# A change to a kernel

A Trainium2 kernel in Tile. Each change is traced through the code before it is run; then its result is given, and at the end why.

## The inputs

From the reference program:

~~~python
D_MODEL = 1024
BATCH = 1
SEQ = 2048
DEPTH = 1
D_MIX = 2 * D_MODEL
A_HEADS = 16
A_HEAD_DIM = 64
A_WIDTH = A_HEADS * A_HEAD_DIM
A_ROT_DIM = A_HEAD_DIM // 4
DILATED_PATTERNS = ((128, 1), (512, 4), (2048, 16))
MLA_HEADS = 8
MLA_Q_RANK = 256
MLA_KV_RANK = 128
MLA_NOPE_DIM = 64
MLA_ROPE_DIM = 32
MLA_V_DIM = 64
MLA_WIDTH = MLA_HEADS * MLA_V_DIM
N_MEM = 256
MEM_HEADS = 4
MEM_HEAD_DIM = 128
MEM_WIDTH = MEM_HEADS * MEM_HEAD_DIM
ROPE_THETA = 500000.0
Q_BLOCK = 128
NORM_EPS = 1e-5
NEG_INF = -1e30
DEEPNORM_ALPHA = (2 * DEPTH) ** 0.25
DEEPNORM_BETA = (8 * DEPTH) ** -0.25
IN_SPLITS = (A_WIDTH, A_WIDTH, A_WIDTH, A_WIDTH,
             MLA_Q_RANK, MLA_KV_RANK, MLA_ROPE_DIM, MLA_WIDTH,
             MEM_WIDTH, MEM_WIDTH)
D_IN = sum(IN_SPLITS)
kernel_name = "hymba_dilated_mla_memory_deepnorm"
_first_inputs = setup_inputs
_narrow_inputs = setup_inputs
~~~

The reference program's inputs, by name, type and shape:

~~~text
x: float32 [1, 2048, 1024]
mem: float32 [1, 256, 1024]
positions: int32 [1, 2048]
g_emb: float32 [1024]
b_emb: float32 [1024]
w_in: float32 [1, 1024, 6048]
g_cq: float32 [1, 256]
g_ckv: float32 [1, 128]
w_uq: float32 [1, 256, 768]
w_ukv: float32 [1, 128, 1024]
w_mem_kv: float32 [1, 1024, 1024]
g_out_a: float32 [1, 1024]
g_out_b: float32 [1, 512]
g_out_m: float32 [1, 512]
w_out: float32 [1, 2048, 1024]
g_post: float32 [1, 1024]
b_post: float32 [1, 1024]
~~~

## The kernel

This version passes the check below. Parts that the changes do not touch are left out, as marked.

~~~python
import math
from collections import deque
from contextlib import ExitStack
import concourse.bass as bass
import concourse.tile as tile
from concourse import mybir
from concourse.masks import make_identity
from concourse._compat import with_exitstack
F32 = mybir.dt.float32
F32R = mybir.dt.float32r
F16 = mybir.dt.float16
BF16 = mybir.dt.bfloat16
# ... lines 13 to 15 left out
AX = mybir.AxisListType
PSUM = bass.MemoryType.PSUM
DRAM = bass.MemoryType.DRAM
S, D, P = 2048, 1024, 128
NT, NCH, NQ = S // P, D // P, S // 512
AH, AE = 16, 64
BH, BR = 8, 32
# ... lines 23 to 31 left out
def R(ap):
    return ap.bitcast(F32R)
# ... lines 34 to 36 left out
def two_pi_parts():
    import numpy as np
    parts, rest = [], 2.0 * math.pi
    for bits in (8, 8, 8):
        e = math.floor(math.log2(rest))
        q = 2.0 ** (e - bits + 1)
        v = math.floor(rest / q) * q
        parts.append(v)
        rest -= v
    parts.append(float(np.float32(rest)))
    return parts
@with_exitstack
def tile_layer(ctx: ExitStack, tc: tile.TileContext, x, mem, pos, invf, sgn, g_embT, b_embT, g_emb, b_emb, w_in,
               g_cqT, g_ckvT, w_uq, w_ukv, w_mkv, g_outT, w_out, g_post, b_post, out):
    nc = tc.nc
    dram = ctx.enter_context(tc.tile_pool(name="dram", bufs=1, space=DRAM))
# ... lines 53 to 59 stand in the diff
    def bank(kind, dt=F32):
        pool, width = banks[kind]
        return pool.tile([P, (512 if dt == F32 else 1024) * width], dt, tag=kind, name="ps_" + kind)
    def ps_mm():
        return bank("mm")
    def ps_x(dt=F32):
        return bank("x", dt)
    def ps_o():
        return bank("o")
    def in_order(*more):
        return tc.manual_schedule(engines={mybir.EngineType.PE, *more})
    def scratch(name, shape, dt=F32):
        return dram.tile(shape, dt, name=name)
    qh_n = scratch("qh_n", [AH, AE, S])
# ... lines 74 to 78 left out
    va_d = scratch("va_d", [AH // 2, S + WRAP, 258], F16)
# ... lines 80 to 87 left out
    mqh_d = scratch("mqh_d", [BH, 96, S])
    mql_d = scratch("mql_d", [BH, 96, S])
    mkh_d = scratch("mkh_d", [BH, 64, S])
    mkl_d = scratch("mkl_d", [BH, 64, S])
    krh_d = scratch("krh_d", [32, S])
    krl_d = scratch("krl_d", [32, S])
    vb_d = scratch("vb_d", [BH // 2, S, 258], F16)
    un_b = scratch("un_b", [1, BH * 64], BF16)
    ob_d = scratch("ob_d", [S, BH * 64])
# ... lines 97 to 103 left out
    ident_h = cpool.tile([P, P], F16, name="ident_h")
# ... lines 105 to 111 left out
    def rsqrt(pool, dst, var, tag, bufs=2):
        shp = list(var.shape)
        sd = pool.tile(shp, F32, tag=tag + "a", bufs=bufs, name="rs_sd")
        nc.scalar.activation(sd, var, AF.Sqrt, bias=eps_t, scale=1.0)
        y0 = pool.tile(shp, F32, tag=tag + "b", bufs=bufs, name="rs_y0")
        nc.vector.reciprocal(y0, sd)
        t0 = pool.tile(shp, F32, tag=tag + "a", bufs=bufs, name="rs_t0")
        nc.vector.tensor_tensor(out=t0, in0=y0, in1=y0, op=ALU.mult)
        t1 = pool.tile(shp, F32, tag=tag + "c", bufs=bufs, name="rs_t1")
        nc.vector.scalar_tensor_tensor(out=t1, in0=var, scalar=EPS, in1=t0, op0=ALU.add, op1=ALU.mult)
# ... lines 122 to 124 left out
    def mm3(ps, chunks, between=None):
# ... lines 126 to 145 left out
    def paced(idle, rate):
        calls = [0]
        def between():
            calls[0] += 1
            k = calls[0] - idle
            if k > 0:
                for _ in range(int(k * rate) - int((k - 1) * rate)):
                    step()
# ... lines 154 to 167 left out
    def value_block(vpool, chunks, vnat, unscale_row, dst, vt_bufs=1, both=False):
# ... lines 169 to 192 left out
        def turn(half, src, o):
            def go():
# ... lines 195 to 198 left out
                vo, pv = vnat[:, half * 8:half * 8 + 8, :, o:o + 64], pt[:].rearrange("p (t h e) -> p t h e", t=8, h=2)
# ... lines 200 to 209 left out
    early = ExitStack()
    sets, msets, vsets = [None, None], [None, None], [None, None]
    with ExitStack() as p1:
        psum(p1, mm=(3, 1), x=(3, 1), o=(2, 1))
        wpool = p1.enter_context(tc.tile_pool(name="w1", bufs=2, reuse_waits="tile"))
        gz = p1.enter_context(tc.tile_pool(name="gz", bufs=2, reuse_waits="tile"))
# ... lines 216 to 224 left out
        def norm_in(p0, g):
# ... lines 226 to 240 left out
            for c in range(0, NCH, 2):
# ... lines 242 to 246 left out
                for k in range(2):
                    nc.scalar.activation(hf[:, k, :], pt[:, 256 * k:256 * k + 256], AF.Identity, bias=bT[:, c + k:c + k + 1],
                                         scale=gT[:, c + k:c + k + 1])
# ... lines 250 to 254 left out
        def project(w, n, between=None):
# ... lines 256 to 260 left out
        class Sink:
            def __init__(self, is_q, d8):
                self.is_q, self.d8 = is_q, d8
                self.hr = sk.tile([P, S], F32, tag="st_hr", name="st_hr")
                self.lr = sl.tile([P, S], F32, tag="st_lr", name="st_lr") if is_q else None
# ... lines 266 to 289 left out
        def tables():
            with tc.tile_pool(name="tg", bufs=1, reuse_waits="tile", side="right") as p0:
# ... lines 292 to 296 left out
                pf = p0.tile([P, 384], F32, name="pf")
# ... lines 298 to 301 left out
                for which, turn in ((0, 0.25), (1, 0.0)):
# ... lines 303 to 306 left out
                    k2 = p0.tile([P, 384], F32, tag="tk", bufs=2, name="k2")
# ... lines 308 to 349 left out
        with tc.tile_pool(name="sk", bufs=2, reuse_waits="tile", side="right") as sk:
            with tc.tile_pool(name="p0", bufs=1, side="right") as p0:
# ... lines 352 to 367 left out
            with tc.tile_pool(name="ro", bufs=1, reuse_waits="tile", side="right") as ro:
                rotary(False)
                with tc.tile_pool(name="sl", bufs=2, reuse_waits="tile", side="right") as sl:
# ... lines 371 to 383 left out
        with tc.tile_pool(name="va", bufs=2, reuse_waits="tile", side="right") as va:
# ... lines 385 to 404 left out
        with tc.tile_pool(name="gm", bufs=2, reuse_waits="tile", side="right") as gm:
# ... lines 406 to 418 left out
            def maxima(pair):
# ... lines 420 to 423 left out
                mc = gm.tile([P, 96], F32, tag="d1m", name="d1m")
# ... lines 425 to 465 left out
        def memory_kv(p0):
# ... lines 467 to 473 left out
            def turn_mem(c):
# ... lines 475 to 478 left out
                pv = pt[:].rearrange("p (k s) -> p k s", k=2)
                nc.scalar.copy(R(memh[:, c:c + 2, :]), pv)
                nc.vector.tensor_tensor(out=R(meml[:, c:c + 2, :]), in0=pv, in1=memh[:, c:c + 2, :], op=ALU.subtract)
            def finish(b, ps):
                t = p0.tile([P, 2, 256], F32, tag="mkv", bufs=2, name="mkv")
                if b < MH:
                    nc.scalar.copy(R(t[:, 0, :]), ps[:, 0:256])
                    nc.vector.tensor_tensor(out=R(t[:, 1, :]), in0=ps[:, 0:256], in1=t[:, 0, :], op=ALU.subtract)
                    nc.sync.dma_start(out=mkv_d[b], in_=t)
                    return
                vt = p0.tile([P, 256], F32, tag="mvt", bufs=2, name="mvt")
                nc.scalar.copy(vt, ps[:, 0:256])
                def turn():
                    pt = ps_x()
                    for i in range(2):
                        nc.tensor.transpose(pt[:, i * P:(i + 1) * P], vt[:, i * P:(i + 1) * P], ident)
                    pv = pt[:, 0:256].rearrange("p (k e) -> p k e", k=2)
                    nc.scalar.copy(R(t[:, :, 0:P]), pv)
                    nc.vector.tensor_tensor(out=R(t[:, :, P:2 * P]), in0=pv, in1=t[:, :, 0:P], op=ALU.subtract)
                    nc.sync.dma_start(out=mkv_d[b], in_=t)
                fill.insert(2, turn)
            def block(b):
                got = {}
# ... lines 502 to 510 left out
                            nc.tensor.matmul(got["ps"][:, 0:256], R(a[:, c, :]), R(m[:, c, :]), start=(c == 0 and j == 0),
                                             stop=(c == NCH - 1 and j == 2))
# ... lines 513 to 519 left out
            for i, (_, parts) in enumerate(blocks):
                if i + 2 < len(blocks):
                    weigh, last = blocks[i + 2][0], parts[3]
# ... lines 523 to 525 left out
        with tc.tile_pool(name="pm", bufs=2, reuse_waits="tile", side="right") as pm:
# ... lines 527 to 530 left out
            for h in range(AH):
                ph = slice(8 * h, 8 * h + 8)
# ... lines 533 to 548 left out
        with tc.tile_pool(name="ma", bufs=2, reuse_waits="tile", side="right") as ma:
            scale = P ** -0.5
            def memory_chunk(h, n, kk, mv, qh, ql):
                pth = ma.tile([P, 2, 512], F32, tag="pth", name="pth")
                ptl = ma.tile([P, 2, 512], F32, tag="ptl", name="ptl")
                rd = ma.tile([P, 4], F32, tag="mrd", name="mrd")
                om = ma.tile([P, 4, P], F32, tag="om", name="om")
                prs = {}
                def scores(i):
                    qs = slice(i * P, (i + 1) * P)
                    sc = ps_x()
                    mm3(sc[:, 0:256], [(qh[:, qs], ql[:, qs], kk[:, 0, :], kk[:, 1, :])])
                    nm = ma.tile([P, 2], F32, tag="mnm", bufs=4, name="mnm")
                    nc.vector.tensor_reduce(out=nm[:, 0:1], in_=sc[:, 0:256], axis=AX.X, op=ALU.max)
                    nc.vector.tensor_scalar(out=nm[:, 1:2], in0=nm[:, 0:1], scalar1=-scale, scalar2=None, op0=ALU.mult)
                    pr = ma.tile([P, 256], F32, tag="mpr", bufs=4, name="mpr")
                    den = ma.tile([P, 1], F32, tag="mdn", bufs=4, name="mdn")
                    nc.scalar.activation(pr, sc[:, 0:256], AF.Exp, bias=nm[:, 1:2], scale=scale, accum_out=den)
                    nc.vector.reciprocal(rd[:, i:i + 1], den)
                    prs[i] = pr
                def turn(i):
# ... lines 570 to 573 left out
                    pv = pt[:, 0:256].rearrange("p (k q) -> p k q", k=2)
                    nc.scalar.copy(R(pth[:, :, qs]), pv)
                    nc.vector.tensor_tensor(out=R(ptl[:, :, qs]), in0=pv, in1=pth[:, :, qs], op=ALU.subtract)
                def values(i):
                    qs = slice(i * P, (i + 1) * P)
                    po = ps_o()
                    for k in range(2):
                        nc.tensor.matmul(po[:, 0:256], R(pth[:, k, qs]), R(mv[:, k, :]), start=(k == 0), stop=False)
                        nc.tensor.matmul(po[:, 0:128], R(ptl[:, k, qs]), R(mv[:, k, 0:P]), start=False, stop=(k == 1))
                    t = ma.tile([P, P], F32, tag="omt", name="omt")
                    nc.scalar.activation(t, po[:, 128:256], AF.Copy, scale=rd[:, i:i + 1])
                    nc.vector.scalar_tensor_tensor(out=om[:, i, :], in0=po[:, 0:128], scalar=rd[:, i:i + 1], in1=t,
                                                   op0=ALU.mult, op1=ALU.add)
                    if i == 3:
                        nc.sync.dma_start(out=om_d[n * 512:(n + 1) * 512, h * P:(h + 1) * P].rearrange("(i p) e -> p i e", p=P), in_=om)
# ... lines 589 to 596 left out
            for h in range(MH):
# ... lines 598 to 602 left out
                for n in range(NQ):
                    ps = project(w, n, two_steps)
                    qh = ma.tile([P, 512], F32, tag="mqh", bufs=3, name="mqh")
                    ql = ma.tile([P, 512], F32, tag="mql", bufs=3, name="mql")
# ... lines 607 to 611 left out
        with tc.tile_pool(name="cl", bufs=2, reuse_waits="tile", side="right") as cl:
# ... lines 613 to 669 left out
        with tc.tile_pool(name="kr", bufs=2, reuse_waits="tile", side="right") as cl:
# ... lines 671 to 673 left out
            for n in range(NQ):
# ... lines 675 to 683 left out
                t2 = cl.tile([32, 512], F32, tag="k2", bufs=1, name="k2")
# ... lines 685 to 687 left out
                kh = cl.tile([32, 512], F32, tag="k4", bufs=1, name="kh")
                nc.scalar.copy(R(kh[:]), t3)
                kl = cl.tile([32, 512], F32, tag="k5", bufs=1, name="kl")
# ... lines 691 to 719 left out
        if True:
            with tc.tile_pool(name="up", bufs=2, side="right", reuse_waits="tile") as up:
# ... lines 722 to 742 left out
                def up_chunk(n):
# ... lines 744 to 761 left out
                    def up_kv(b):
                        ps = ps_x()
# ... lines 764 to 770 left out
                    def rope(which):
# ... lines 772 to 775 left out
                        for first, other, op, r0 in ((pa, pb, ALU.subtract, 64), (pb, pa, ALU.add, 80)):
                            t1 = up.tile([P, 512], F32, tag="u1", bufs=1, name="u1")
                            nc.vector.tensor_tensor(out=t1, in0=first, in1=tb[:, 0, :], op=ALU.mult)
                            t2 = up.tile([P, 512], F32, tag="ul", name="u2")
                            nc.vector.tensor_tensor(out=t2, in0=other, in1=tb[:, 1, :], op=ALU.mult)
                            nc.gpsimd.tensor_tensor(out=t1, in0=t1, in1=t2, op=op)
                            split_store(t1[:], mqh_d[:, r0:r0 + 16, c], mql_d[:, r0:r0 + 16, c], nc.gpsimd)
                    def values(b):
                        ps = up_kv(4 + b)
                        vh = up.tile([P, 512], F16, tag="vh", bufs=1, name="vh")
                        nc.scalar.activation(vh, ps, AF.Copy, scale=vscale[:, 1, b:b + 1])
                        vl = up.tile([P, 512], F16, tag="vl", bufs=1, name="vl")
                        nc.vector.scalar_tensor_tensor(out=vl, in0=ps, scalar=vscale[:, 1, b:b + 1], in1=vh, op0=ALU.mult, op1=ALU.subtract)
                        lat["v", b] = vh, vl
                    def turn(b):
                        pt = bank("o", F16)
# ... lines 792 to 795 left out
                        pv = pt[:].rearrange("p (k t h e) -> p k t h e", k=2, t=4, h=2)
                        nc.scalar.copy(vnat[:, :, :, 0:64], pv[:, 0])
                        nc.vector.tensor_copy(vnat[:, :, :, 65:129], pv[:, 1])
# ... lines 799 to 801 left out
                    q, k, v, t = ([at(f, b) for b in range(4)] for f in (queries, keys, values, turn))
                    return [load] + [None] * 4 + [q[0], None, q[1], q[2], None, q[3], at(rope, 0), at(rope, 1), v[0], k[0], t[0],
                                                  v[1], k[1], t[1], v[2], k[2], t[2], v[3], k[3], t[3]]
                for n in range(NQ):
                    fill.extend(up_chunk(n))
                fill.popleft()()
# ... lines 808 to 811 left out
            s0 = early.enter_context(ExitStack())
            sets[0] = head_set(s0.enter_context(tc.tile_pool(name="s0", bufs=1, side="right")), WRAP)
            load_head(0)
            two = [(g, weights(B_G + g)) for g in (14, 15)]
            for n in (3, 0, 1, 2):
                for g, w in two:
                    gate_chunk(g, w, n, step)
                if n == 3:
                    hpools[3].close()
                    vs0 = early.enter_context(ExitStack())
                    vsets[0] = value_set(vs0.enter_context(tc.tile_pool(name="vs0", bufs=1, side="right")))
                    vals0 = load_values(0)
                    ones_rows(sets[0])
# ... lines 825 to 840 stand in the diff
        n = len(items)
        for i, (ph, pl, v) in enumerate(items):
# ... lines 843 to 859 stand in the diff
    class Head:
        def __init__(self, h):
            self.qh, self.ql, self.kl, self.kh = msets[h % 2]
            nc.gpsimd.memset(self.kh[96:97, :], 1.0)
            nc.sync.dma_start(out=self.qh[0:96, :], in_=mqh_d[h])
            nc.sync.dma_start(out=self.kh[0:64, :], in_=mkh_d[h])
            nc.sync.dma_start(out=self.kh[64:96, :], in_=krh_d)
            nc.sync.dma_start(out=self.ql[0:96, :], in_=mql_d[h])
            nc.sync.dma_start(out=self.kl[0:64, :], in_=mkl_d[h])
            nc.sync.dma_start(out=self.kl[64:96, :], in_=krl_d)
            self.mc = None
            heads[h] = self
        def product(self, ps, t, n):
            if t % 4 == 0 and n == 0:
                self.mc = hq.tile([P, 4, NQ], F32, tag="lmc", name="lmc")
            nc.tensor.matmul(ps, R(self.qh[0:96, t * P:(t + 1) * P]), R(self.kh[0:96, n * 512:(n + 1) * 512]), start=True, stop=True)
        def max_step(self, m, i):
            t, n = 4 * m + i // NQ, i % NQ
            ps = ps_x()
            self.product(ps, t, n)
            nc.vector.tensor_reduce(out=self.mc[:, t % 4, n:n + 1], in_=ps, axis=AX.X, op=ALU.max)
        def max_end(self):
            self.mx = hq.tile([P, 4], F32, tag="lmx", name="lmx")
            nc.vector.tensor_reduce(out=self.mx, in_=self.mc, axis=AX.X, op=ALU.max)
        def max_turn(self, m, pt):
            mx = self.mx
            nc.tensor.transpose(pt[0:4, 0:P], mx, ident)
            mr = hq.tile([4, P], F32, tag="lmr", name="lmr")
            nc.scalar.activation(R(mr[:]), pt[0:4, 0:P], AF.Copy, scale=-1.0)
            nc.sync.dma_start(out=self.qh[96:97, m * 512:(m + 1) * 512], in_=mr)
    heads = {}
    late = ctx.enter_context(ExitStack())
    m0 = late.enter_context(ExitStack())
# ... lines 893 to 900 stand in the diff
        da = p3.enter_context(tc.tile_pool(name="da", bufs=2, reuse_waits="tile"))
        def mask_tile(name):
            t = da.tile([P, 512], BF16, bufs=1, name=name)
            nc.gpsimd.memset(t, 0.0)
            return t
        def keep(t, c0, shape, coef, base, cm):
            v = t[:, c0:c0 + shape[0] * shape[1]].rearrange("p (a b) -> p a b", a=shape[0])
            nc.gpsimd.affine_select(out=v, in_=v, pattern=[[coef[0], shape[0]], [coef[1], shape[1]]], base=base,
                                    channel_multiplier=cm, compare_op=ALU.is_ge, fill=NEG)
        masks = {}
        for pat, shape, coef in ((1, (16, 8), (1, 16)), (2, (4, 32), (1, 4))):
            neg = (-coef[0], -coef[1])
            inner = mask_tile(f"in{pat}")
# ... lines 914 to 932 left out
        stage = [[da.tile([P, 16, 130], F32, bufs=1, name=f"so{g}_{i}") for i in range(STB[g])] for g in range(3)]
        def store(pair, g, st):
            if g == 2:
                nc.sync.dma_start(out=AP(oa_d[2], 130 * pair, [[16 * W, P], [W, 16], [1, 130]]), in_=st)
                return
            if g == 0:
                nc.sync.dma_start(out=AP(oa_d[0], 130 * pair, [[W, P], [P * W, 16], [1, 130]]), in_=st)
                return
            for a in range(4):
                nc.sync.dma_start(out=AP(oa_d[1], 16 * a * W + 130 * pair, [[64 * W, 32], [W, 16], [1, 130]]), in_=st[32 * a:32 * a + 32])
        class Out:
            def __init__(self, pair, e, g):
                self.pair, self.e, self.g, self.stage, self.n, self.po, self.lo = pair, e, g, stage[g][pair % STB[g]], 0, None, 0
            def add(self, items):
                if self.po is None:
                    self.po, self.lo = ps_o(), self.n
                s = self.n - self.lo
                attend(self.po[:, 65 * s:65 * s + 65], items)
                self.n += 1
                if s == 5 or self.n == 16:
                    k = self.n - self.lo
                    nc.vector.tensor_copy(self.stage[:, self.lo:self.n, 65 * self.e:65 * self.e + 65],
                                          self.po[:, 0:65 * k].rearrange("p (t c) -> p t c", c=65))
                    self.po = None
                if self.n == 16 and self.e == 1:
                    store(self.pair, self.g, self.stage)
        def head_units(pair, e, vals):
            ks, qs, q1, kk = (t[0:n, :] for t, n in zip(sets[e], (P, P, 65, 65)))
            v1, v2, v3 = vals
            ve = slice(129 * e, 129 * e + 129)
# ... lines 963 to 986 left out
            def unit1(u):
                def scores():
                    return score(u, [first1 if u == 0 else two1(4 * u), two1(4 * u + 2)])
                def values(pp):
                    if u == 0:
                        kp = []
                        for i, t in enumerate(pp):
                            c = da.tile([P, P], F16, tag=f"kp{i}", name="kp")
                            nc.gpsimd.tensor_copy(c, t[:, P:2 * P])
                            kp.append(c)
                        have[16, 15] = kp[0][:], kp[1][:]
                        have[0, 0] = cut(pp, 0)
                        have[1, 0], have[1, 1] = cut(pp, 2), cut(pp, 3)
                    for kap in range(4 * u + (2 if u == 0 else 0), 4 * u + 4):
                        i = 2 * (kap - 4 * u)
                        have[kap, kap - 1], have[kap, kap] = cut(pp, i), cut(pp, i + 1)
                    for t in range(max(0, 4 * u - 1), 4 * u + 3):
                        out1.add([(*have[z, t], v1[:, (z - 1) % 16, ve]) for z in (t, t + 1)])
                    if u == 3:
                        out1.add([(*have[z, 15], v1[:, z - 1, ve]) for z in (15, 16)])
                return scores, values
            inner2, edge2 = masks[2]
            out2 = Out(pair, e, 1)
            def unit2(c):
                def q2win(tiles):
                    return lambda t: t.rearrange("p (a c t j) -> p c t a j", a=4, c=4, j=32)[:, c, tiles]
                def key2(kap):
                    st = c + 4 * (128 * kap - 64)
                    return slice(st, st + 4 * 127 + 1, 4)
                def scores():
                    return score(4 + c, [([(2 * P, key2(4), q2win(slice(0, 4, 3))), (2 * P, key2(1), q2win(slice(0, 2)))], edge2),
                                         ([(2 * P, key2(2), q2win(slice(1, 3))), (2 * P, key2(3), q2win(slice(2, 4)))], inner2)])
                def values(pp):
                    for a, ka, b, kb in ((0, 4, 2, 1), (3, 1, 4, 2), (5, 2, 6, 3), (7, 3, 1, 4)):
                        out2.add([(*cut(pp, i), v2[:, kap - 1, c, ve]) for i, kap in ((a, ka), (b, kb))])
                return scores, values
            out3 = Out(pair, e, 2)
            def unit3(g):
                def scores():
                    return score(8 + g, [([(P, slice(r, r + 16 * 127 + 1, 16), (lambda t, r=r: t[:, r * P:(r + 1) * P]))
                                    for r in range(8 * g + 4 * b, 8 * g + 4 * b + 4)], diag) for b in range(2)])
                def values(pp):
                    for i in range(8):
                        out3.add([(*cut(pp, i), v3[:, 8 * g + i, ve])])
                return scores, values
            for u in range(4):
                yield unit1(u)
            for c in range(4):
                yield unit2(c)
            for g in range(2):
                yield unit3(g)
        def all_units():
            vals = vals0
            for h in range(AH):
                if h % 2 and h + 1 < AH:
                    following = load_values(h // 2 + 1)
                units = head_units(h // 2, h % 2, vals)
                if h == 0:
                    ones_rows(sets[1])
                if h + 1 < AH:
                    load_head(h + 1)
                    for i, unit in enumerate(units):
                        yield unit
                        for piece in PIECES.get(i, ()):
                            repeat_parts(h + 1, piece)
                        if h + 2 == AH and i == 4:
                            vs0.close()
                    if h + 2 == AH:
                        s0.close()
                else:
                    lvp = late.enter_context(tc.tile_pool(name="lv", bufs=1, side="right"))
                    lv.extend(lvp.tile([P, NT * 258], F16, name=f"lv{i}") for i in range(2))
# ... lines 1059 to 1090 stand in the diff
        ua, ub = row(fp, un_a, D, "ua", BF16), row(fp, un_b, 512, "ub", BF16)
        wo0 = p4.enter_context(tc.tile_pool(name="wo0", bufs=1))
        woh = []
        wol = []
        ys = [[wo0.tile([P, 2 * D], F32, name=f"y{i}_0") for i in "hl"]]
        finals = {}
        def load_raw(pool, c, bufs=2):
            raw = pool.tile([P, D], F32, tag="wo_raw", bufs=bufs, name="wo_raw")
            nc.sync.dma_start(out=raw, in_=w_out[c * P:(c + 1) * P, :])
            return raw
        def high(pool, raw):
            woh.append(pool.tile([P, D], F32, name=f"woh{len(woh)}"))
            nc.scalar.copy(R(woh[-1][:]), raw)
        def low(pool, raw, engine):
            c = len(wol)
            wol.append(pool.tile([P, D], F32, name=f"wol{c}"))
            engine.tensor_tensor(out=R(wol[c][:]), in0=raw, in1=woh[c], op=ALU.subtract)
# ... lines 1108 to 1112 left out
        def prepare(t):
            rows = slice(t * P, (t + 1) * P)
# ... lines 1115 to 1118 left out
            y = y_of[t] = lv[0][:].bitcast(F32)[:, 0:2 * D]
            nc.sync.dma_start(out=y[:, 1024:1536], in_=ob_d[rows, :])
            nc.sync.dma_start(out=y[:, 1536:2048], in_=om_d[rows, :])
            if t:
                load_gate(t, lv[1][:].bitcast(F32)[:, 0:2 * D])
# ... lines 1124 to 1128 left out
            rd = fp.tile([P, AH, 1], F32, tag="rd", name="rd")
            nc.vector.reciprocal(rd, oa[:, 0, :, 64:65])
            ya = y[:, 0:1024].rearrange("p (h e) -> p h e", h=AH)
            nc.vector.tensor_tensor(out=ya, in0=oa[:, 0, :, 0:64], in1=rd[:].to_broadcast([P, AH, 64]), op=ALU.mult)
# ... lines 1133 to 1135 left out
            nc.gpsimd.tensor_tensor(out=y[:, 0:1024], in0=y[:, 0:1024], in1=ua, op=ALU.mult)
            nc.gpsimd.tensor_tensor(out=y[:, 1024:1536], in0=y[:, 1024:1536], in1=ub, op=ALU.mult)
# ... lines 1138 to 1143 left out
            nc.vector.tensor_scalar(out=ms[:, 0:1], in0=ss[:, 0:1], scalar1=1.0 / 1024, scalar2=None, op0=ALU.mult)
            nc.vector.tensor_scalar(out=ms[:, 1:3], in0=ss[:, 1:3], scalar1=1.0 / 512, scalar2=None, op0=ALU.mult)
            rs = fp.tile([P, 3], F32, tag="rsg", bufs=2, name="rsg")
            rsqrt(fp, rs, ms, "rf")
            for g, (a, b) in enumerate(groups):
                nc.vector.tensor_scalar(out=y[:, a:b], in0=y[:, a:b], scalar1=rs[:, g:g + 1], scalar2=None, op0=ALU.mult)
        def turn(t, q, pt):
# ... lines 1151 to 1153 left out
            c = slice(512 * q, 512 * q + 512)
            yh, yl = ys[t % 2]
            y = y_of[t][:, c]
            nc.vector.tensor_tensor(out=y, in0=pt, in1=gates[t][:, c], op=ALU.mult)
# ... lines 1158 to 1160 left out
        def sums_of(t):
            if t not in sums:
                both = bank("s") if 0 < t < NT - 1 else None
                sums[t] = (both[:, 0:512], both[:, 512:1024]) if both is not None else (ps_x()[:], ps_x()[:])
            return sums[t]
        def products(t, halves, count=1):
            po, (yh, yl) = sums_of(t), ys[t % 2]
            for _ in range(count):
                k = done[t, halves[0]]
                kc = slice(k * P, (k + 1) * P)
                for i, (a, w) in enumerate(((yh, woh[k]), (yh, wol[k]), (yl, woh[k]))):
                    for n in halves:
                        nc.tensor.matmul(po[n], R(a[:, kc]), R(w[:, n * 512:(n + 1) * 512]), start=(k == 0 and i == 0),
# ... lines 1174 to 1180 stand in the diff
        w0 = []
        def last_head(n, k2):
            if n == 0 and k2 == 0:
                m0.close()
                w0.append(late.enter_context(tc.tile_pool(name="wl0", bufs=1, side="right")))
            if n == 0 or n == 2:
                if k2 % 2:
                    c = len(wol)
                    low(w0[0], load_raw(la, c, 1), nc.gpsimd if c % 2 else nc.vector)
            if n == 1 and k2 == 3:
# ... lines 1191 to 1267 stand in the diff
                for c in range(8, NT):
                    raw = load_raw(wr, c, 4)
                    if c >= EARLY:
                        high(rest, raw)
                    low(rest, raw, nc.gpsimd if c in (9, 12, 15) else nc.vector)
            yp = tail.enter_context(tc.tile_pool(name="y1", bufs=1))
            ys.append([yp.tile([P, 2 * D], F32, name=f"y{i}_1") for i in "hl"])
            for t in range(NT):
                if t + 1 < NT:
                    prepare(t + 1)
                r, mv, bs = finals.pop(t), fp.tile([P, 2], F32, tag="mvf", name="mvf"), fp.tile([P, 2, 6], F32, tag="bs", name="bs")
                def residual(n):
                    c = slice(n * 512, (n + 1) * 512)
                    nc.vector.scalar_tensor_tensor(out=r[:, c], in0=r[:, c], scalar=ALPHA, in1=sums_of(t)[n], op0=ALU.mult, op1=ALU.add)
                    nc.vector.bn_stats(bs[:, n, :], r[:, c])
                if t < NT - 1:
                    for k in range(done[t, 0], NT):
                        if k in TURNS:
                            turn(t + 1, TURNS.index(k), ps_o())
                        products(t, (0, 1))
                    residual(0)
                    residual(1)
                else:
                    for n in range(2):
                        products(t, (n,), NT)
# ... lines 1293 to 1296 left out
                for n, engine in ((0, nc.gpsimd if t < NT - 1 else nc.vector), (1, nc.gpsimd)):
                    c = slice(n * 512, (n + 1) * 512)
                    nc.vector.tensor_scalar(out=r[:, c], in0=r[:, c], scalar1=mv[:, 0:1], scalar2=rr, op0=ALU.subtract, op1=ALU.mult)
                    engine.tensor_tensor(out=r[:, c], in0=r[:, c], in1=gp[:, c], op=ALU.mult)
# ... lines 1301 to 1303 left out
def layouts(inp):
# ... lines 1305 to 1313 left out
    k1, k2 = list(range(4480, 4496)), list(range(4496, 4512))
    cols += (k1 + k2 + k2 + k1) * 2
# ... lines 1316 to 1348 left out
def kernel(**inputs):
# ... lines 1350 to 1354 left out
    args = [nc.dram_tensor(f"in_{n}_dram", a.shape, mybir.dt.from_np(a.dtype), kind="ExternalInput").ap() for n, a in arrays.items()]
    shape, dtype = _OUT
    args.append(nc.dram_tensor("out_0_dram", shape, mybir.dt.from_np(np.dtype(dtype)), kind="ExternalOutput").ap())
# ... lines 1358 to 1361 left out
~~~

## The check

Each version is built for the chip and then run in the instruction-level simulator with its race detector on. The run must end, and the outputs must be finite and agree with the reference within bounds. A version can fail by a data race, a semaphore race, a deadlock, NaN or inf, wrong values, a read of memory that it has not written, or a refusal by the build. The simulator fills memory that was never written with NaN and refuses most reads of bytes that still belong to an earlier tile. Tile gives a tile its slot at its first write; tiles of one tag take their slots in the order in which the code first writes them, while other ready work may be reordered; a deadlock over slots is found when the kernel is built.

## Change 1, to the kernel above

~~~diff
--- before.py
+++ after.py
@@ -53,7 +53,6 @@
     cpool = ctx.enter_context(tc.tile_pool(name="const", bufs=1))
     banks = {}
     def psum(stack, **kinds):
-        banks.clear()
         for kind, (bufs, width) in kinds.items():
             pool = stack.enter_context(tc.tile_pool(name="ps_" + kind, bufs=bufs, space=PSUM, reuse_waits="tile"))
             banks[kind] = (pool, width)
@@ -825,16 +824,14 @@
                     for i in range(8):
                         repeat_parts(0, i)
     W2 = 1024
-    pool_bufs = [4, 6]
-    def probabilities(pool, ps, scale, lo_engine, hi_engine=None):
-        pf = pool.tile([P, W2], F32, tag="pf", bufs=pool_bufs[0], name="pf")
+    def probabilities(pool, ps, scale, lo_engine, hi_engine=None, bufs=(4, 6), pair=None):
+        pf = pool.tile([P, W2], F32, tag="pf", bufs=bufs[0], name="pf")
         nc.scalar.activation(pf, ps, AF.Exp, bias=shift_t, scale=scale)
-        ph = pool.tile([P, W2], F16, tag="ph", bufs=pool_bufs[1], name="ph")
+        ph, pl = pair or [pool.tile([P, W2], F16, tag=tag, bufs=bufs[1], name=tag) for tag in ("ph", "pl")]
         if hi_engine is None:
             nc.scalar.activation(ph, ps, AF.Exp, bias=shift_t, scale=scale)
         else:
             hi_engine.tensor_copy(ph, pf)
-        pl = pool.tile([P, W2], F16, tag="pl", bufs=pool_bufs[1], name="pl")
         lo_engine.tensor_tensor(out=pl, in0=pf, in1=ph, op=ALU.subtract)
         return ph, pl
     def attend(po, items):
@@ -843,17 +840,19 @@
             nc.tensor.matmul(po[:, 0:65], ph, v[:, 0:65], start=(i == 0), stop=False, skip_group_check=True)
             nc.tensor.matmul(po[:, 0:64], ph, v[:, 65:129], start=False, stop=False, skip_group_check=True)
             nc.tensor.matmul(po[:, 0:65], pl, v[:, 0:65], start=False, stop=(i == n - 1), skip_group_check=True)
-    def pipelined(units, ahead, between=lambda: None):
-        wait = []
-        for scores, values in units:
-            got = scores()
-            if len(wait) == ahead:
-                f, g = wait.pop(0)
-                f(g)
-            wait.append((values, got() if callable(got) else got))
-        for f, g in wait:
-            between()
-            f(g)
+    class Pipeline:
+        AHEAD = 3
+        def __init__(self):
+            self.wait = deque()
+        def push(self, scores, values):
+            finish = scores()
+            if len(self.wait) == self.AHEAD:
+                self.pop()
+            self.wait.append((values, finish()))
+        def pop(self):
+            values, got = self.wait.popleft()
+            values(got)
+    pipe = Pipeline()
     def cut(pp, i):
         return pp[0][:, P * i:P * i + P], pp[1][:, P * i:P * i + P]
     hq = ctx.enter_context(tc.tile_pool(name="hq", bufs=1))
@@ -893,8 +892,89 @@
     lv = []
     def load_lv(pair):
         nc.sync.dma_start(out=lv[pair % 2][:].rearrange("p (t c) -> p t c", c=258), in_=vb_d[pair].rearrange("(t p) c -> p t c", p=P))
-    with ExitStack() as p3:
-        psum(p3, s=(3, 2), o=(2, 1))
+    def latent_units(h):
+        def begin():
+            if h in (1, 3, 5):
+                load_lv((h + 1) // 2)
+            if h + 1 < BH:
+                Head(h + 1)
+            for _ in range(HIGHS[h]):
+                high(wo0, load_raw(la, len(woh), 1))
+        vp = lv[h // 2 % 2][:].rearrange("p (t h c) -> p t h c", h=2, c=129)
+        cur = heads[h]
+        e = h % 2
+        acc = {}
+        def unit(n, k2):
+            c = slice(n * 512, (n + 1) * 512)
+            early = h == n == 0 and k2 < 2
+            def scores():
+                ps = bank("s")
+                for i in range(2):
+                    kc = slice((2 * k2 + i) * P, (2 * k2 + i + 1) * P)
+                    b = ps[:, 512 * i:512 * i + 512]
+                    nc.tensor.matmul(b, R(cur.kh[0:97, kc]), R(cur.qh[0:97, c]), start=True, stop=False)
+                    nc.tensor.matmul(b, R(cur.kh[0:96, kc]), R(cur.ql[0:96, c]), start=False, stop=False)
+                    nc.tensor.matmul(b, R(cur.kl[0:96, kc]), R(cur.qh[0:96, c]), start=False, stop=True)
+                    if i == 0 and ended:
+                        last = ended.pop()
+                        last[0].max_turn(last[1], ps_x())
+                next(ahead, None)
+                next(ahead, None)
+                if h == BH - 1:
+                    last_head(n, k2)
+                if early:
+                    return lambda: probabilities(da, ps, 96 ** -0.5, lo_eng(), pair=early_pairs[k2])
+                return lambda: probabilities(la, ps, 96 ** -0.5, lo_eng(), bufs=(3, 5))
+            def values(pp):
+                if k2 == 0:
+                    acc[n] = ps_o()
+                po = acc[n]
+                for j in range(2):
+                    v = vp[:, 2 * k2 + j, e, :]
+                    for i in range(4):
+                        o = po[:, 65 * i:65 * i + 65]
+                        ph, pl = cut(pp, 4 * j + i)
+                        nc.tensor.matmul(o, ph, v[:, 0:65], start=(k2 == 0 and j == 0 and i == 0), stop=False, skip_group_check=True)
+                        nc.tensor.matmul(o[:, 0:64], ph, v[:, 65:129], start=False, stop=False, skip_group_check=True)
+                        nc.tensor.matmul(o, pl, v[:, 0:65], start=False, stop=(k2 == 7 and j == 1 and i == 3), skip_group_check=True)
+                if k2 == 7:
+                    pv = po[:, 0:260].rearrange("p (i c) -> p i c", c=65)
+                    so = la.tile([P, 4, 64], F32, tag="lso", bufs=1, name="lso")
+                    rd = la.tile([P, 4, 1], F32, tag="lrd", name="lrd")
+                    nc.vector.reciprocal(rd, pv[:, :, 64:65])
+                    nc.vector.tensor_tensor(out=so, in0=pv[:, :, 0:64],
+                                            in1=rd[:].to_broadcast([P, 4, 64]), op=ALU.mult)
+                    nc.sync.dma_start(out=ob_d[512 * n:512 * n + 512, h * 64:h * 64 + 64].rearrange("(t p) c -> p t c", p=P), in_=so)
+            return scores, values
+        for n in range(NQ):
+            for k2 in range(8):
+                if (n, k2) == (0, 0 if h else 2):
+                    begin()
+                yield unit(n, k2)
+    def all_heads():
+        for h in range(BH):
+            yield from latent_units(h)
+    def maxima_ahead():
+        for h in range(BH):
+            for m in range(NQ):
+                for i in range(16):
+                    if 64 * h + 16 * m + i >= 16:
+                        heads[h].max_step(m, i)
+                        if i == 15:
+                            heads[h].max_end()
+                            ended.append((heads[h], m))
+                        yield
+    lo_turn = [0]
+    def lo_eng():
+        lo_turn[0] += 1
+        return nc.gpsimd if lo_turn[0] % 3 == 0 else nc.vector
+    HIGHS = (2, 2, 2, 2, 2, 0, 0, 0)
+    ended = []
+    ahead, mla = maxima_ahead(), all_heads()
+    psum(ctx, o=(2, 1))
+    p3, ps3 = ctx.enter_context(ExitStack()), ExitStack()
+    if True:
+        psum(ps3, s=(3, 2))
         sets[1] = head_set(p3.enter_context(tc.tile_pool(name="s1", bufs=1)), WRAP)
         vs1 = p3.enter_context(tc.tile_pool(name="vs1", bufs=1))
         vsets[1] = value_set(vs1)
@@ -1059,32 +1139,34 @@
                     msets[0] = head_set(m0.enter_context(tc.tile_pool(name="m0", bufs=1, side="right")))
                     head = Head(0)
                     load_lv(0)
-                    load_lv(1)
                     for i, unit in enumerate(units):
                         yield unit
-                        if i >= 5:
-                            yield max_unit(head, i - 5)
+                        if i in MAXU:
+                            max_tile(head, MAXU.index(i))
                 if h % 2 and h + 1 < AH:
                     vals = following
-        def max_unit(head, t):
-            def scores():
-                for n in (0, 2):
-                    ps = bank("s")
-                    for i in range(2):
-                        head.product(ps[:, 512 * i:512 * i + 512], t, n + i)
-                    nc.vector.tensor_reduce(out=head.mc[:, t % 4, n:n + 2], in_=ps[:].rearrange("p (i k) -> p i k", i=2), axis=AX.X, op=ALU.max)
-                if t == 3:
-                    head.max_end()
-                if t == 4:
-                    head.max_turn(0, bank("s"))
-            return scores, lambda pp: None
-        with in_order(mybir.EngineType.Activation, mybir.EngineType.DVE, mybir.EngineType.Pool):
-            pipelined(all_units(), 3)
+        def max_tile(head, t):
+            for n in (0, 2):
+                ps = bank("s")
+                for i in range(2):
+                    head.product(ps[:, 512 * i:512 * i + 512], t, n + i)
+                nc.vector.tensor_reduce(out=head.mc[:, t % 4, n:n + 2], in_=ps[:].rearrange("p (i k) -> p i k", i=2), axis=AX.X, op=ALU.max)
+            if t == 3:
+                head.max_end()
+        MAXU = (3, 5, 7, 8)
+        EALL = mybir.EngineType.Activation, mybir.EngineType.DVE, mybir.EngineType.Pool
+        with in_order(*EALL):
+            for unit in all_units():
+                pipe.push(*unit)
+            heads[0].max_turn(0, bank("s"))
+            early_pairs = [[lv[1][:, W2 * i:W2 * i + W2] for i in (2 * k, 2 * k + 1)] for k in range(2)]
+            ps3.close()
+            psum(ctx, s=(2, 2), x=(2, 1))
+            for _ in range(2):
+                pipe.push(*next(mla))
+            pipe.pop()
+        p3.close()
     with ExitStack() as p4:
-        lo_turn = [0]
-        def lo_eng():
-            lo_turn[0] += 1
-            return nc.gpsimd if lo_turn[0] % 3 == 0 else nc.vector
         EARLY, TURNS = 10, (11, 12, 13, 14)
         fp = p4.enter_context(tc.tile_pool(name="fin", bufs=1, reuse_waits="tile"))
         gp, bp = row(fp, g_post, D, "gp"), row(fp, b_post, D, "bp")
@@ -1174,7 +1256,6 @@
                                          stop=(k == NT - 1 and i == 2))
                 for n in halves:
                     done[t, n] = k + 1
-        psum(p4, s=(2, 2), x=(2, 1), o=(2, 1))
         la_pool = ExitStack()
         msets[1] = head_set(la_pool.enter_context(tc.tile_pool(name="m1", bufs=1)))
         la = la_pool.enter_context(tc.tile_pool(name="la", bufs=2, reuse_waits="tile"))
@@ -1191,77 +1272,12 @@
                 prepare(0)
             if n == 3 and k2 in (0, 2, 4, 6):
                 turn(0, k2 // 2, ps_x())
-        def head_units(h):
-            if h in (3, 5):
-                load_lv((h + 1) // 2)
-            vp = lv[h // 2 % 2][:].rearrange("p (t h c) -> p t h c", h=2, c=129)
-            cur = heads[h]
-            if h + 1 < BH:
-                Head(h + 1)
-            for _ in range(2 if h < 5 else 0):
-                high(wo0, load_raw(la, len(woh), 1))
-            e = h % 2
-            acc = {}
-            def unit(n, k2):
-                c = slice(n * 512, (n + 1) * 512)
-                def scores():
-                    ps = bank("s")
-                    for i in range(2):
-                        kc = slice((2 * k2 + i) * P, (2 * k2 + i + 1) * P)
-                        b = ps[:, 512 * i:512 * i + 512]
-                        nc.tensor.matmul(b, R(cur.kh[0:97, kc]), R(cur.qh[0:97, c]), start=True, stop=False)
-                        nc.tensor.matmul(b, R(cur.kh[0:96, kc]), R(cur.ql[0:96, c]), start=False, stop=False)
-                        nc.tensor.matmul(b, R(cur.kl[0:96, kc]), R(cur.qh[0:96, c]), start=False, stop=True)
-                        if i == 0 and ended:
-                            last = ended.pop()
-                            last[0].max_turn(last[1], ps_x())
-                    next(ahead, None)
-                    next(ahead, None)
-                    if h == BH - 1:
-                        last_head(n, k2)
-                    return probabilities(la, ps, 96 ** -0.5, lo_eng())
-                def values(pp):
-                    if k2 == 0:
-                        acc[n] = ps_o()
-                    po = acc[n]
-                    for j in range(2):
-                        v = vp[:, 2 * k2 + j, e, :]
-                        for i in range(4):
-                            o = po[:, 65 * i:65 * i + 65]
-                            ph, pl = cut(pp, 4 * j + i)
-                            nc.tensor.matmul(o, ph, v[:, 0:65], start=(k2 == 0 and j == 0 and i == 0), stop=False, skip_group_check=True)
-                            nc.tensor.matmul(o[:, 0:64], ph, v[:, 65:129], start=False, stop=False, skip_group_check=True)
-                            nc.tensor.matmul(o, pl, v[:, 0:65], start=False, stop=(k2 == 7 and j == 1 and i == 3), skip_group_check=True)
-                    if k2 == 7:
-                        pv = po[:, 0:260].rearrange("p (i c) -> p i c", c=65)
-                        so = la.tile([P, 4, 64], F32, tag="lso", bufs=1, name="lso")
-                        rd = la.tile([P, 4, 1], F32, tag="lrd", name="lrd")
-                        nc.vector.reciprocal(rd, pv[:, :, 64:65])
-                        nc.vector.tensor_tensor(out=so, in0=pv[:, :, 0:64],
-                                                in1=rd[:].to_broadcast([P, 4, 64]), op=ALU.mult)
-                        nc.sync.dma_start(out=ob_d[512 * n:512 * n + 512, h * 64:h * 64 + 64].rearrange("(t p) c -> p t c", p=P), in_=so)
-                return scores, values
-            for n in range(NQ):
-                for k2 in range(8):
-                    yield unit(n, k2)
-        def all_heads():
-            for h in range(BH):
-                yield from head_units(h)
-        def maxima_ahead():
-            for h in range(BH):
-                for m in range(NQ):
-                    for i in range(16):
-                        if 64 * h + 16 * m + i >= 20:
-                            heads[h].max_step(m, i)
-                            if i == 15:
-                                heads[h].max_end()
-                                ended.append((heads[h], m))
-                            yield
-        ended = []
-        ahead = maxima_ahead()
         with in_order():
-            pool_bufs[:] = [3, 5]
-            pipelined(all_heads(), 3, lambda: products(0, (0, 1), 1))
+            for unit in mla:
+                pipe.push(*unit)
+            while pipe.wait:
+                products(0, (0, 1), 1)
+                pipe.pop()
         la_pool.close()
         with in_order(), tc.tile_pool(name="wo1", bufs=1) as rest, ExitStack() as tail:
             with tc.tile_pool(name="wr", bufs=1) as wr:
~~~

### Trace

1. The diff, in order.
 - `psum` no longer clears `banks`, so kinds left by an earlier phase stay in the dictionary.
 - `probabilities` takes `bufs` and an optional `pair` for `ph`/`pl`; tags `pf`, `ph`, `pl`.
 - `pipelined` becomes `Pipeline` with `AHEAD = 3`; `finish()` is always called.
 - The latent unit code moves ahead of the dilated phase; `begin()` holds the `lv` loads, `Head(h + 1)` and the `high` calls, and runs at (0, 2) for h = 0. The first two units use `early_pairs` in `lv[1]`.
 - `maxima_ahead` starts at step 16 instead of 20.
 - PSUM: `o=(2,1)` on `ctx`, `s=(3,2)` on `ps3`, later `s=(2,2), x=(2,1)` on `ctx`.
 - `max_unit` (t = 0 to 4, pipelined) becomes `max_tile` (t = 0 to 3, direct); `load_lv(1)` moves to h = 1.
 - Two latent units are pushed before `p3.close()`; the tail loop pushes the rest and drains.

2. PSUM count. The dilated phase has o 2×1 + s 3×2 = 8 banks. After `ps3.close()` it has o 2 + s 2×2 + x 2×1 = 8 banks. PSUM has 8 banks per partition, so both fit. `o` opens first and `ps3` is last in that space, so closing it frees the top. Stale `mm` and `x` entries remain in `banks` during the dilated phase, but the printed units there use only `s` and `o`; `ps_x` is first reached in the latent units, after the new `x` is installed.

3. Pipeline. After `all_units()` three entries wait. Pushing mla unit 0 runs its scores, pops one dilated entry, then calls `finish()`. Unit 1 does the same, and `pipe.pop()` removes the third dilated entry. Two latent entries remain, with pairs in `lv[1]`. Do they touch `da` after `p3.close()`? Their `pf` is from `da`, but its reads (the copy to `pl`) are issued inside `probabilities`, before the close. `score` itself lies in left-out lines; a callable return is not printed, though the old loop accepted one.

4. `early_pairs`. `lv[1]` is `[P, NT * 258]` = 4128 fp16 columns. The slices run over 0:1024, 1024:2048, 2048:3072 and 3072:4096, which is inside. Who overwrites it? `load_lv(1)` runs in `begin()` of h = 1, at unit 32, long after units 0 and 1 are popped at pushes 4 and 5; Tile orders the write after those reads. Heads 2 and 3 read pair 1 from `lv[1]`, loaded by then. h = 3 loads pair 2 into `lv[0]` after heads 0 and 1; h = 5 loads pair 3 into `lv[1]` after heads 2 and 3. Closed.

5. Late names. `begin()` for h = 0 uses `la`, `wo0`, `high` and `msets[1]`. It runs when the third unit is requested, in the p4 loop, after `msets[1]` and `la` are set. Units 0 and 1 need only `da`, `lv`, `heads[0]`, `hq` and the banks, all of which exist. `lo_eng` is now defined earlier. Closed.

6. First maxima. `MAXU = (3, 5, 7, 8)` runs t = 0, 1, 2, 3 during head 15's ten units. At t = 0, n = 0 `product` makes `mc`; each t fills four columns; at t = 3 `max_end` reduces to `mx`. Then `heads[0].max_turn(0, bank("s"))` writes `qh[96:97, 0:512]`. Latent units 0 to 7 read `cur.qh[0:97, 0:512]`, so chunk 0 is written before its readers.

7. Does the new step count keep chunk 1 ahead of its readers? `maxima_ahead` skips until `64 * h + 16 * m + i >= 16`, that is h = 0, m = 1, i = 0. Each unit's `scores` calls `next(ahead, None)` twice, after its matmuls. Unit 0 does i = 0, 1; unit 1 does i = 2, 3; unit 5 does i = 10, 11; unit 7 does i = 14, 15. Only in unit 7 does `if i == 15` call `max_end()` and append `(heads[0], 1)` to `ended`.

8. Who consumes it? The line `if i == 0 and ended:` stands inside the loop of `scores`, after the three matmuls of i = 0. In unit 7 that test ran before the append, so `ended` was empty. The next test is in unit 8, which is n = 1, k2 = 0, with `c = slice(512, 1024)`. Its first instruction is `nc.tensor.matmul(b, R(cur.kh[0:97, kc]), R(cur.qh[0:97, c]), start=True, stop=False)`, reading row 96, columns 512 to 1023. Only after this and two more matmuls does `max_turn(1, ps_x())` issue the DMA into `qh[96:97, 512:1024]`.

9. Did the earlier margin cover this? Formerly `max_unit` also did t = 4, four steps of m = 1, and the generator began at 20: i = 4, 5 in unit 0 and i = 14, 15 in unit 5. `max_turn(1)` came in unit 6, two units before unit 8. The change removes exactly t = 4 and starts at 16, so all maxima are still computed, but two units later, and the turn lands after the first read.

10. Could another line have written that row? `Head.__init__` loads `qh[0:96, :]` and sets only `kh[96:97, :]` to 1. The only printed write to `qh` row 96 is `max_turn`, by chunk, and only chunk 0 has had it. The body of `head_set` is left out; nothing printed shows a fill of this row. Could the scheduler help? Tile orders dependencies by code order, and a read coded before a write becomes write-after-read, so the DMA is held behind the matmul. `in_order()` also keeps the PE in code order. The read therefore precedes the write on every schedule.

11. Later chunks repeat it. Step 47 falls in unit 15 and its turn in unit 16, whose first matmuls read m = 2; h = 1, m = 0 ends in unit 31 and is turned inside unit 32. For h ≥ 2 the row holds a previous head's maxima for i = 0 and the right ones for i = 1, so key blocks of one query would be shifted differently. That fault would be wrong values, but comes after unit 8.

12. Weighing. Banks, `lv` reuse, closures and pool closing hold in the printed lines. The certain fault is met first in unit 8 of latent head 0: the matmul reads 512 columns of `qh` partition 96 that nothing printed has written, in an SBUF area that earlier right-side pools may have used. The forecast is a refusal of that read as unwritten or foreign memory; NaN reaching the output is the next likeliest form, and wrong values would follow only if a left-out line fills the row.

Verdict before the run: it reads memory that it has not written, or goes out of bounds (chance of passing: 4 in 100).

### Result

The version read memory that it had not written, or went out of bounds.

~~~text
RuntimeError: Attempt to read data for sbuf tensor hq0_20609 (id: 2642) accessed memory that's potentially conflicting with
  - v2_13407 (line 694, id: 2135)
~~~

## Trying a fix

Step 8 found this fault. hq0_20609 is likely the `qh` of `msets[0]`, and v2_13407 an earlier value tile on its bytes. Steps 16 to 19, lost with t = 4, must run before latent unit 0; this restores every later margin from step 11 too.

~~~diff
--- before.py
+++ after.py
@@ -1163,4 +1163,6 @@
             ps3.close()
             psum(ctx, s=(2, 2), x=(2, 1))
+            for _ in range(4):
+                next(ahead)
             for _ in range(2):
                 pipe.push(*next(mla))
~~~

Unit 0 now starts at step 20, so step 31 falls in unit 5 and its turn in unit 6, before unit 8 reads chunk 1. Chunk 2 is turned in unit 14 and the next head's chunk 0 in unit 30, before units 16 and 32. The four steps use the new `x` banks, and `mx` of chunk 0 is already turned. A second fault in the hand-over or in `lv[1]` could still show, but none is seen. Chance of passing: 84 in 100.

The patched version passed the check.

The run confirms the patched order in the check; it was not run on a chip. It cures the fault. It gives up four steps of the intended later start: they run before unit 0, outside any latent unit's `scores`. "must run before latent unit 0" is too strong: two extra steps within units 0 to 6 already bring chunk 1's turn to unit 7. What the two tensor names stand for was a guess at left-out lines.

## Why change 1 failed

The deciding rule, that the simulator refuses most reads of bytes that still belong to an earlier tile, this matmul's among them, comes from the check and the message. Before the change, `max_unit` at t = 4 and the start at 20 kept each turn ahead of its chunk's first read. By the code a chip would be harmed too (not run): stale bytes would shift one key block's scores, and Tile keeps the later write behind the read.

The trace in hindsight. Steps 7 and 8 decided it, and both hold. What step 3 calls the copy to `pl` is a subtraction. Step 10 rested on the left-out `head_set` for who fills row 96; the refusal settles that nothing had filled the refused bytes. Of step 12's "earlier right-side pools may have used", the message settles that an earlier tile held the bytes, but it does not name that tile's pool. Step 11's later turns move from units 16 and 32 to units 14 and 30 in the patched version. The left-out `score` in step 3 and the early pairs of step 4 raise no fault in its run.

To carry over. When a change alters how many steps a look-ahead generator has done before its consumer starts, recount the unit in which each chunk is finished and delivered, and compare it with the first instruction that reads that chunk, including the order inside that one unit.
